# A change to a kernel

A Trainium2 kernel in Tile. Each change is traced through the code before it is run; then its result is given, and at the end why.

## The inputs

From the reference program:

~~~python
D_MODEL = 1024
BATCH = 1
SEQ = 512
DEPTH = 2
CHUNK = 64
Q_BLOCK = 128
N_MIXERS = 4
HEAD_DIM = 64
GW = D_MODEL // N_MIXERS
HG = GW // HEAD_DIM
CG = GW // HG
DQ = HEAD_DIM // 2
RW_DECAY_RANK = 32
RW_A_RANK = 32
RW_GATE_RANK = 64
RW_GN_EPS = 64e-5
SG_CHUNK = 128
D_FF = 2816
FFN_CONV = 3
ROPE_THETA = 10000.0
EPS = 1e-6
NEG_INF = -1e30
A_SIZES = [GW, GW, GW, RW_DECAY_RANK, RW_A_RANK, RW_GATE_RANK]
B_SIZES = [GW, GW, GW]
C_SIZES = [GW, GW]
D_SIZES = [GW, GW, GW, HG]
GROUP_COLS = [sum(A_SIZES), sum(B_SIZES), sum(C_SIZES), sum(D_SIZES)]
N_IN = sum(GROUP_COLS)
DEPTH_2 = 1
GRID_W = 64
CTX_LEN = 256
N_MIXERS_2 = 2
GLA_HEADS = 4
GLA_KDIM = D_MODEL // 2
GLA_VDIM = D_MODEL
GLA_KHEAD = GLA_KDIM // GLA_HEADS
GLA_VHEAD = GLA_VDIM // GLA_HEADS
GLA_GATE_RANK = 16
GLA_GATE_NORM = 16.0
GLA_CHUNK = 64
POOL_WINDOWS = (2, 4, 8, 16)
POOL_GROUP = D_MODEL // len(POOL_WINDOWS)
N_EXPERTS = 16
N_EXPERT_GROUPS = 4
TOP_K = 2
D_EXPERT = D_MODEL // 2
def setup_inputs(seed=0):
    out = dict(first_inputs(seed))
    for name, value in second_inputs(seed + 1).items():
        if name != "x":
            out[name + "_2"] = value
    return out
def setup_inputs(seed=0):
    import zlib
    import numpy as np
    out = dict(_drawn_inputs(seed))
    spreads = {}
    factors = {'rw_a0': 4.173,
     'rw_k_k': 22.183,
     'rw_k_a': 3.582,
     'rw_ln_g': 4.36,
     'rw_ln_b': 8.0,
     'df_lam_q1': 8.0,
     'df_lam_k1': 7.702,
     'df_lam_q2': 3.647,
     'df_lam_k2': 2.998,
     'df_q_g': 8.0,
     'df_k_g': 5.031,
     'df_sub_g': 2.764,
     'sg_b': 3.221,
     'sg_ln_g': 4.397,
     'sg_ln_b': 7.712,
     'fx_q_g': 5.176,
     'fx_k_g': 8.0,
     'ffn_conv_b': 3.388,
     'c_ctx_2': 3.059,
     'norm1_g_2': 3.927,
     'gla_b_gate_2': 2.702,
     'gla_norm_g_2': 16.006,
     'final_g_2': 8.61,
     'norm2_g_2': 8.0,
     'b_router_2': 6.357}
    for name, (base, spread) in spreads.items():
        noise = np.random.default_rng([zlib.crc32(name.encode()), seed]).standard_normal(out[name].shape)
        drawn = base * np.exp(spread * noise) if base else spread * noise
        out[name] = jnp.asarray(drawn.astype(out[name].dtype))
    for name, factor in factors.items():
        out[name] = (out[name] * factor).astype(out[name].dtype)
    return out
~~~

## The kernel

This version passes the check below. Parts that the changes do not touch are left out, as marked.

~~~python
import math
from contextlib import ExitStack, contextmanager
import ml_dtypes
import numpy as np
import concourse.bass as bass
import concourse.tile as tile
from concourse import mybir
import concourse._compat as _compat
def _quiet(msg, *args, **kwargs):
    pass
_compat.warn_once_per_call_stack = _quiet
_compat.log.warn_once_per_call_stack = _quiet
# ... lines 13 to 21 left out
S = 512
NT = S // P
D = 1024
KC = D // P
# ... lines 26 to 30 left out
D_FF = 2816
FT = D_FF // P
# ... lines 33 to 37 left out
WB = 3
# ... lines 39 to 48 left out
    same = (s // 64) == (t // 64)
# ... lines 50 to 76 left out
class Engine:
    def __init__(self, net, eng):
        self._net, self._eng = net, eng
# ... lines 80 to 89 left out
class Core:
    def __init__(self, net, nc):
        for e in ("tensor", "vector", "scalar", "gpsimd", "sync"):
            setattr(self, e, Engine(net, getattr(nc, e)))
# ... lines 94 to 96 left out
def weave(*parts, rounds=None, others=False):
    parts = [[g, n, 0] for g, n in parts]
    first, last = parts[0], parts[-1]
    while parts and not (others and parts == [first]):
        for x in sorted(parts, key=lambda q: q[2] / q[1]):
            x[2] += 1
            try:
                if next(x[0]):
                    x[2] -= 1
                    continue
            except StopIteration:
                parts.remove(x)
            break
        if rounds and last[2] > rounds:
            return
class Modulation:
    def __init__(self, net, w, b, parts, rows):
        self.net, self.w, self.b, self.parts = net, w, b, parts
# ... lines 115 to 117 left out
    def step(self, shared=False):
        net = self.net
        nc = net.nc
        if self.bias is None:
            self.bias = net.columns(net.gp, "modb", [("b", 48, [(self.b.rearrange("(r p) -> r p", p=P), 0)])], 2)["b"]
        if self.ready:
            r, accs = self.ready
            ps = net.mm_ps()
            net.unordered(ps)
            for j, (_, _, acc) in enumerate(accs):
                for i in range(4):
                    nc.tensor.matmul(ps[:, 4 * j + i:4 * j + i + 1], acc[:, i * P:(i + 1) * P], net.ones1, start=True, stop=True)
# ... lines 130 to 135 left out
        accs = [(c, out, net.t(net.gp, [P, S], F32, "gacc", 2)) for c, last, out in self.parts if r < last]
        for k in range(KC):
            if net.idle_weights:
                tag = ("whi", "wlo")[k % 2]
                raw = net.t(net.wp, [P, 1024], F32, tag, WB)[:, :S]
            else:
                raw = net.t(net.gp, [P, S], F32, "gw", 2)
# ... lines 143 to 154 left out
class Net:
    def __init__(self, tc, ctx, A):
# ... lines 157 to 162 left out
        self.wp = ctx.enter_context(tc.tile_pool(name="weights", bufs=2))
        self.hp = ctx.enter_context(tc.tile_pool(name="hidden", bufs=1))
        self.lp = ctx.enter_context(tc.tile_pool(name="layer", bufs=1))
        self.gp = ctx.enter_context(tc.tile_pool(name="modulations", bufs=1))
# ... lines 167 to 185 left out
        self.ones32 = self.t(self.cp, [P, 32], F32, "ones32")
        nc.vector.memset(self.ones32, 1.0 / D)
# ... lines 188 to 194 left out
    def t(self, pool, shape, dt, tag, bufs=None):
        self.n += 1
        kw = {} if bufs is None else {"bufs": bufs}
# ... lines 198 to 202 left out
    def first_write(self, out, r):
        name = getattr(getattr(out, "tensor", None), "name", None) or getattr(out, "name", None)
        tag = self.pending.pop(name, None)
        if tag is None or not self.straight:
# ... lines 207 to 212 left out
    def block_pools(self, i):
        old = self.sp, self.lp
        with self.tc.tile_pool(name=f"small{i}", bufs=2) as self.sp, self.tc.tile_pool(name=f"layer{i}", bufs=1) as self.lp:
            yield
        self.sp, self.lp = old
    def mm_ps(self):
        return self.t(self.ps, [P, S], F32, "mm", MM)
    def sm_ps(self):
        return self.t(self.ps, [P, S], F32, "sm", SM)
    def sa_ps(self):
        return self.t(self.ps, [P, S], F32, "sa", SA)
# ... lines 224 to 227 left out
    def kb(self, n=S):
        return self.scratch("kb", n)
# ... lines 230 to 245 left out
    def columns(self, pool, tag, rows, bufs=None):
# ... lines 247 to 250 left out
        rt = self.t(self.gp, [P, P], F32, "colrows", 1)
        for name, r, aps in rows:
            where[name] = (o, r)
            for ap, c0 in aps:
                nc.sync.dma_start(rt[o:o + r, c0:c0 + ap.shape[-1]], ap)
            o += r
        ps = self.sm_ps()
        nc.tensor.transpose(ps[:, :n], rt[:n, :], self.ident[:n, :n])
# ... lines 259 to 261 left out
    def a_lora(self, mp, lo):
        nc = self.nc
        th = self.t(mp, [P, S], F32, "a_th")
        nc.scalar.activation(th[0:32], lo[0:32], AF.Tanh)
        nc.scalar.copy(th[32:64], lo[32:64])
        nc.scalar.activation(th[64:P], lo[64:P], AF.Tanh, scale=0.5)
        nc.vector.tensor_scalar(th[64:P], th[64:P], 0.5, 0.5, op0=OP.mult, op1=OP.add)
        return th
    def mixer_a(self, pool, jj, r, k, v, th, prm, lora, lng, lnb, done):
        nc, c = self.nc, self.c
        T = lambda shape, tag, bufs=None, dt=F32: self.t(pool, shape, dt, "a_" + tag, bufs)
        f = lambda name: self.ka()
        big = self.t(self.hp, [P, 8 * S], F32, "X", 1)
        piece = lambda i, n=1: big[:, i * S:(i + n) * S]
        col = lambda name: prm[name][:, jj:jj + 1]
# ... lines 277 to 281 left out
        sq = f("sq")
        nc.scalar.activation(sq, k, AF.Square, scale=col("k_k"))
        pss = self.sa_ps()
        for n in range(NT):
            nc.tensor.matmul(pss[:, 2 * n:2 * n + 2], sq[:, n * P:(n + 1) * P], c["head2"], start=True, stop=True)
# ... lines 287 to 292 left out
        pz = self.sa_ps()
# ... lines 294 to 305 left out
        pa = self.sa_ps()
# ... lines 307 to 309 left out
        pb = self.sa_ps()
# ... lines 311 to 334 left out
        pbo = self.sa_ps()
# ... lines 336 to 340 left out
        TK, W = (T([P, NT, P], x) for x in ("TK", "W"))
        for src, dst, sc in ((beta, btm, -1.0), (kh, htm, None), (v, vtm, None)):
            pt = self.sa_ps()
            for n in range(NT):
                nc.tensor.transpose(pt[:, n * P:(n + 1) * P], src[:, n * P:(n + 1) * P], self.ident)
            if sc is None:
                nc.scalar.copy(dst.rearrange("p n u -> p (n u)"), pt)
            else:
                nc.scalar.activation(dst.rearrange("p n u -> p (n u)"), pt, AF.Copy, scale=sc)
            yield
        pg = self.sa_ps()
# ... lines 352 to 355 left out
        for q in range(2):
# ... lines 357 to 359 left out
            pt = self.sa_ps()
# ... lines 361 to 366 left out
            for b in range(2):
                p3 = self.sa_ps()
# ... lines 369 to 377 left out
            for src, d0, d1, sgn in ((beta, abk, abr, -1.0), (kh, akk, akr, 1.0)):
                for b in range(2):
                    p1 = self.sa_ps()
# ... lines 381 to 388 left out
            pv = self.sa_ps()
# ... lines 390 to 398 left out
        for q in range(2):
# ... lines 400 to 402 left out
            pk = self.sa_ps()
# ... lines 404 to 409 left out
            pw = self.sa_ps()
# ... lines 411 to 420 left out
        for cc in range(8):
            n, o = cc // 2, (cc % 2) * 64
            tk = slice(o, o + 64)
            if cc:
                for b in range(2):
                    bs = slice(b * 64, (b + 1) * 64)
                    pw = self.sa_ps()
                    nc.tensor.matmul(pw[tk, :64], TK[bs, n, tk], ST[cc - 1][bs, :], start=True, stop=True)
                    nc.vector.tensor_add(W[tk, n, bs], pw[tk, :64], W[tk, n, bs])
            if cc < 7:
                po = self.sa_ps()
# ... lines 432 to 446 left out
            for b in range(2):
                py = self.sa_ps()
# ... lines 449 to 485 left out
        N, T = (both[:, i * 256:(i + 1) * 256] for i in range(2))
# ... lines 487 to 501 left out
    def a_inverse(self, q, anT):
        nc = self.nc
        T = lambda: self.ka().rearrange("p (h u) -> p h u", h=HG)
# ... lines 505 to 510 left out
        for li in range(len(LEVELS)):
            last = li == len(LEVELS) - 1
            px = self.sa_ps()
# ... lines 514 to 518 left out
            if not last:
                pn = self.sa_ps()
                for h in range(HG):
                    nc.tensor.matmul(pn[:, h * P:(h + 1) * P], ut[:, h], xx[:, h], start=True, stop=True)
            pu = self.sa_ps()
# ... lines 524 to 530 left out
    def group_rms(self, x, groups, width, tag):
        nc = self.nc
        sq = self.kb(groups * width)
        nc.scalar.activation(sq, x, AF.Square)
        ss = self.t(self.sp, [P, groups], F32, tag + "ss")
        nc.vector.tensor_reduce(ss, sq.rearrange("p (g w) -> p g w", w=width), axis=AX.X, op=OP.add)
# ... lines 537 to 571 left out
    def to_rows(self, x, out, scale=1.0):
        nc = self.nc
        pt = self.mm_ps()
# ... lines 575 to 577 left out
    def softmax(self, ps, N, mx, lsum, p):
        nc = self.nc
        nc.vector.tensor_reduce(mx, ps[:, :N], axis=AX.X, op=OP.max, negate=True)
# ... lines 581 to 584 left out
        for kb in range(nb):
# ... lines 586 to 591 left out
        for kb in range(nb):
            nc.tensor.matmul(po[64 * z:64 * z + 64, :P], v[:, kb], pT[:, kb * P:(kb + 1) * P], start=(kb == 0), stop=(kb == nb - 1))
    def b_lambda(self, pool, lams, lambda_init):
# ... lines 595 to 598 left out
        nc.vector.tensor_reduce(ls, pr, axis=AX.X, op=OP.add)
# ... lines 600 to 604 left out
    def b_attend(self, i, qkT, v, nlam, oT):
# ... lines 606 to 611 left out
        for h in range(HG):
            ps = []
            for s in range(2):
                u = 2 * h + s
                b, j = 32 * (u % 4), u // 4
                pq = self.sm_ps()
                nc.tensor.matmul(pq[:, :N], qkT[b:b + 32, j, qs], qkT[b:b + 32, 2 + j, :N], start=True, stop=False)
                nc.tensor.matmul(pq[:, N - 64:N], self.halfb[b:b + 1], self.negb[b:b + 1], start=False, stop=True)
                p = self.kp()
                self.softmax(pq, N, mx[:, u:u + 1], lsum[:, u:u + 1], p)
# ... lines 622 to 633 left out
    def b_norm(self, oT, g, hi, lo):
        nc = self.nc
        pss = self.sm_ps()
        for j in range(2):
            sq = self.kp()
            nc.scalar.activation(sq, oT[:, j], AF.Square)
            for n in range(NT):
                o = 8 * j + 2 * n
                nc.tensor.matmul(pss[:, o:o + 2], sq[:, n * P:(n + 1) * P], self.c["head2"], start=True, stop=True)
# ... lines 643 to 645 left out
        for j in range(2):
# ... lines 647 to 652 left out
            self.split_act(oT[:, j], hi[:, j], lo[:, j])
    def c_weights(self, sgw):
        nc = self.nc
        pt = self.mm_ps()
# ... lines 657 to 662 left out
    def mixer_c(self, m, x, wT, lng, lnb, sgb, out):
# ... lines 664 to 680 left out
        pc = self.mm_ps()
# ... lines 682 to 714 left out
    def d_attend(self, i, qkT, v, parts, oT):
# ... lines 716 to 721 left out
        for h in range(HG):
            b, j = 64 * (h % 2), h // 2
            pq = self.sm_ps()
            nc.tensor.matmul(pq[:, :N], qkT[b:b + 64, j, qs], qkT[b:b + 64, 2 + j, :N], start=True, stop=False)
            nc.tensor.matmul(pq[:, :N], self.ones3[b:b + 3], parts[b:b + 3, h, :N], start=False, stop=False)
            nc.tensor.matmul(pq[:, N - P:N], self.identb, self.causb, start=False, stop=True)
            p = self.kp()
            self.softmax(pq, N, mx[:, h:h + 1], lsum[:, h:h + 1], p)
# ... lines 730 to 737 left out
    def w_split(self, ap):
# ... lines 739 to 742 left out
        for k0 in range(0, K, per):
            k = min(per, K - k0)
            raw = self.t(self.wp, [P, 1024], F32, "wraw", WB)
            hi = self.t(self.wp, [P, 1024], F32R, "whi", WB)
            lo = self.t(self.wp, [P, 1024], F32R, "wlo", WB)
            v = lambda x: x[:, :k * n].rearrange("p (a b) -> p a b", a=k)
            nc.sync.dma_start(v(raw), ap[k0 * P:(k0 + k) * P].rearrange("(k p) n -> p k n", p=P))
            nc.scalar.copy(hi[:, :k * n], raw[:, :k * n])
            nc.vector.tensor_sub(lo[:, :k * n], raw[:, :k * n], hi[:, :k * n].bitcast(F32))
            his += [v(hi)[:, i] for i in range(k)]
            los += [v(lo)[:, i] for i in range(k)]
# ... lines 754 to 757 left out
        mm(ps, w[0], x[1], start=False, stop=False)
        mm(ps, w[1], x[0], start=False, stop=stop)
    def second_params(self):
        A = self.A
        v = lambda ap: [(ap.rearrange("(r p) -> r p", p=P), 0)]
        return self.columns(self.lp, "prm_2", [
            ("norm1_g", 8, v(A["norm1_g_2"][0])), ("norm2_g", 8, v(A["norm2_g_2"][0])),
            ("gla_b", 8, [(A["gla_b_gate_2"][0].rearrange("z (r p) -> (z r) p", p=P), 0)]),
            ("gla_g", 2, v(A["gla_norm_g_2"][0]))])
    def cond(self, aps):
        nc = self.nc
        m = len(aps)
        rt = self.t(self.gp, [P, P], F32, "colrows", 1)
        for i, ap in enumerate(aps):
            nc.sync.dma_start(rt[i * KC:(i + 1) * KC], ap.rearrange("(r p) -> r p", p=P))
        nc.scalar.activation(rt[:m * KC], rt[:m * KC], AF.Silu)
        ps = self.sm_ps()
        nc.tensor.transpose(ps[:, :m * KC], rt[:m * KC], self.ident[:m * KC, :m * KC])
# ... lines 776 to 789 stand in the diff
        pc = self.sm_ps()
        for n in range(nt):
            nc.tensor.matmul(pc[:, n:n + 1], ev[:, n * P:(n + 1) * P], self.c32, start=True, stop=True)
        ss = self.t(self.sp, [P, nt], F32, tag + "ss")
        nc.vector.tensor_scalar(ss, pc[:, :nt], EPS, None, op0=OP.add)
        rs = self.rsqrt(ss, nt, tag + "rs")
        pb = self.sm_ps()
# ... lines 797 to 807 stand in the diff
            nc.scalar.activation(hi[:, kc, :ntok], u[:, :ntok], AF.Identity, bias=sh[:, kc:kc + 1])
            nc.vector.scalar_tensor_tensor(lo[:, kc, :ntok], u[:, :ntok], sh[:, kc:kc + 1], hi[:, kc, :ntok].bitcast(F32),
                                           op0=OP.add, op1=OP.subtract)
    def split_act(self, src, hi, lo, scale=None):
        nc = self.nc
        if scale is None:
            nc.scalar.copy(hi, src)
            nc.vector.tensor_sub(lo, src, hi.bitcast(F32))
        else:
            nc.scalar.activation(hi, src, AF.Copy, scale=scale)
            nc.vector.scalar_tensor_tensor(lo, src, scale, hi.bitcast(F32), op0=OP.mult, op1=OP.subtract)
    def project_rows(self, w, h, m, ntok=S, skip=None):
        ps = self.mm_ps()
        for kc in range(KC):
            if kc == skip:
                continue
            self.mm3(ps[:, :ntok], (w[0][kc][:, m * P:(m + 1) * P], w[1][kc][:, m * P:(m + 1) * P]),
                     (h[0][:, kc, :ntok], h[1][:, kc, :ntok]), kc == 0, kc == KC - 1)
        return ps
    def project_tokens(self, w, h, n, ps, c0, cols):
        sl = slice(n * P, (n + 1) * P)
        for kc in range(KC):
            self.mm3(ps[:, c0:c0 + cols], (h[0][:, kc, sl], h[1][:, kc, sl]), (w[0][kc][:, :cols], w[1][kc][:, :cols]),
                     kc == 0, kc == KC - 1)
    def wcols(self, w, c0, cols):
        return self.w_split(w[:, c0:c0 + cols])
    def new_x(self):
        return self.t(self.hp, [P, 8 * S], F32, "X", 1).rearrange("p (k u) -> p k u", k=KC)
    def residual(self, X, m, ps, g, src=None):
        src = X[:, m] if src is None else src
        self.nc.vector.scalar_tensor_tensor(X[:, m], ps, g, src, op0=OP.mult, op1=OP.add)
    def layer_params(self, l, pool):
# ... lines 840 to 842 left out
        rows = [("norm1_g", 8, v("norm1_g")), ("norm2_g", 8, v("norm2_g")), ("mu", 7, v("rw_mu")),
# ... lines 844 to 846 left out
        prm = self.columns(pool, "prm", rows)
        cw = lambda k: [(A["ffn_conv"][l, k].rearrange("(r p) -> r p", p=P), 0)]
        prm.update(self.columns(pool, "prm1", [("cw0", 44, cw(0)), ("cw1", 44, cw(1))]))
        prm.update(self.columns(pool, "prm2", [("cw2", 44, cw(2)), ("cb", 44, v("ffn_conv_b"))]))
        nc.vector.tensor_scalar(prm["sub_g"], prm["sub_g"], 1.0 - self.lambda_init(l), None, op0=OP.mult)
        nc.vector.tensor_scalar(prm["fxq"], prm["fxq"], HD ** -0.5, None, op0=OP.mult)
        return prm
# ... lines 854 to 860 left out
    def mix(self, l, h, prm, mp, new_y, mods):
# ... lines 862 to 874 left out
        for i, nm in enumerate(("df_lam_q1", "df_lam_k1", "df_lam_q2", "df_lam_k2")):
            nc.sync.dma_start(lams[:, i], A[nm][l].unsqueeze(0).to_broadcast([P, DQ]))
# ... lines 877 to 881 left out
        nc.vector.tensor_scalar(omu, prm["mu"], -1.0, 1.0, op0=OP.mult, op1=OP.add)
        pa = {}
        def a_tile(m, wv, wm):
# ... lines 885 to 887 left out
            nc.vector.scalar_tensor_tensor(t[:, 1:], ps[:, :S - 1], prm["mu"][:, m:m + 1], t[:, 1:], op0=OP.mult, op1=OP.add)
# ... lines 889 to 893 left out
        def by_token(c0, use):
            wv = self.wcols(w, c0, GW)
            for m in range(2):
                ps = self.mm_ps()
# ... lines 898 to 905 left out
        new_qk = lambda: self.t(mp, [P, 4, S], F32, "qk", 2)
        y = {}
        def a_done(j):
            pt = self.mm_ps()
# ... lines 910 to 912 left out
        def mixer_a(j):
            while 4 + j not in pa:
                yield True
            yield from self.mixer_a(mp, j, pa[j], pa[2 + j], pa[4 + j], th, prm, lora, lng, lnb, lambda r: y.update({j: r}))
# ... lines 917 to 929 left out
        def d_project():
            yield from values(2688, vD)
            yield from by_token(2176, lambda m, ps: self.d_qk(0, m, ps, prm["fxq"], qkD))
            yield from by_token(2432, lambda m, ps: self.d_qk(1, m, ps, prm["fxk"], qkD))
            pf = self.mm_ps()
            wf = self.wcols(w, 2944, HG)
            for kc in range(KC):
                self.mm3(pf[:HG], (wf[0][kc], wf[1][kc]), (h[0][:, kc], h[1][:, kc]), kc == 0, kc == KC - 1)
# ... lines 938 to 960 left out
        def close():
            nonlocal yT
            yT = new_y()
# ... lines 964 to 968 left out
            self.b_norm(yb, prm["sub_g"], yT[0][:, 2:4], yT[1][:, 2:4])
# ... lines 970 to 973 left out
        def most_out():
            for j in range(2):
                self.split_act(yd[:, j], yT[0][:, 6 + j], yT[1][:, 6 + j])
            for m in range(KC):
                if m % 4 == 0:
                    part.append(new_qk())
                if m % 2 == 0:
                    wo = self.wcols(A["w_out"][l], m * P, 256)
                xo = self.kb()
                nc.sync.dma_start(xo, self.xd[:, m])
                ps = self.project_rows(wo, yT, m % 2, skip=1)
                nc.vector.scalar_tensor_tensor(part[-1][:, m % 4], ps, mods[:, 16 + m:17 + m], xo, op0=OP.mult, op1=OP.add)
                yield
        part = []
        a_steps = then(lambda: mixer_a(0), lambda: mixer_a(1))
        weave((a_steps, 2), (b_project(), 1), rounds=6)
        weave((a_steps, W_A), (then(b_mix, d_mix), W_D), (then(d_project, lambda: a_pair(1), c_mix, close), W_P),
              *([(self.filling(FILL[l]), FILL[l])] if FILL[l] else []), others=True)
# ... lines 992 to 1004 stand in the diff
        act = []
        def conv(ps, m, tag):
            t = self.kb()
            nc.scalar.activation(t, ps, AF.Identity, scale=prm["cw2"][:, m:m + 1], bias=prm["cb"][:, m:m + 1])
# ... lines 1009 to 1014 stand in the diff
                a = conv(self.project_rows(self.wcols(up, i * P, P), h, 0), i, "f_a")
                g = conv(self.project_rows(self.wcols(up, D_FF + i * P, P), h, 0), FT + i, "f_g")
                nc.scalar.activation(g, g, AF.Silu)
                nc.vector.tensor_mul(a, a, g)
                hi = self.t(fp, [P, S], F32R, "f_hi", 12)
                lo = self.t(fp, [P, S], F32R, "f_lo", 12)
                self.split_act(a, hi, lo)
                act.append((hi, lo))
                if i % 2:
                    self.fill(1)
            for m in range(KC):
                w = self.w_split(down[k0 * P:k1 * P, m * P:(m + 1) * P])
                ps = self.mm_ps()
# ... lines 1028 to 1033 stand in the diff
                self.later.pop(0)
    def filling(self, n):
        for _ in range(n):
            self.fill(1, True)
            yield
    def need(self, mod):
        while mod.step():
            pass
        if mod in self.later:
# ... lines 1043 to 1048 stand in the diff
            self.idle_weights = l == 0
            self.need(parts[0])
            self.idle_weights = False
# ... lines 1052 to 1069 stand in the diff
            xt = self.t(self.wp, [P, 1024], F32, "wraw", WB)
            nc.sync.dma_start(xt[:, :D], src[n * P:(n + 1) * P, :])
            for q in range(2):
                pt = self.sm_ps()
                for k in range(4):
                    nc.tensor.transpose(pt[:, k * P:(k + 1) * P], xt[:, (4 * q + k) * P:(4 * q + k + 1) * P], self.ident)
                nc.vector.tensor_copy(X[:, 4 * q:4 * q + 4, n * P:(n + 1) * P], pt.rearrange("p (k u) -> p k u", k=4))
    def gla_low(self, h, wga, ntok, tag):
        nc = self.nc
        ps = self.mm_ps()
        for kc in range(KC):
            self.mm3(ps[:64, :ntok], (wga[0][:, kc], wga[1][:, kc]), (h[0][:, kc, :ntok], h[1][:, kc, :ntok]), kc == 0, kc == KC - 1)
        low = self.t(self.mp, [P, ntok], F32, tag, 1)
        nc.scalar.copy(low[:64], ps[:64, :ntok])
        return low
    def gla_gate(self, low, wgb, bg, hd, z, ntok, out, chunk):
        nc = self.nc
        ps = self.mm_ps()
        r = slice(32 * z, 32 * z + 16)
        b = bg[:, 4 * z + hd:4 * z + hd + 1]
        nc.tensor.matmul(ps[:, :ntok], wgb[r, hd * P:(hd + 1) * P], low[r], start=True, stop=True)
        m, e = self.kb(ntok), self.kb(ntok)
        nc.vector.tensor_scalar(m, ps[:, :ntok], b, 0.0, op0=OP.add, op1=OP.min)
        nc.scalar.activation(e, ps[:, :ntok], AF.Abs, bias=b)
# ... lines 1094 to 1098 left out
        for c in range(ntok // chunk):
# ... lines 1100 to 1102 left out
    def gla_context(self, T, w, wga, wgb, bg, mods, g, S0):
# ... lines 1104 to 1106 left out
        nc.vector.scalar_tensor_tensor(gs, mods[:, 8:16], 1.0, g, op0=OP.add, op1=OP.mult)
        ss = self.t(self.sp, [P, NC, 2], F32, "gc_ss")
        rows = {}
        for n in range(NC):
            for q in range(2):
                x = rows[n, q] = T([P, S], f"qd{n}" if q else f"kt{n}")
                nc.sync.dma_start(x, A["ctx_2"][0, n * P:(n + 1) * P, q * S:(q + 1) * S])
                nc.scalar.activation(self.kb(), x, AF.Square, accum_out=ss[:, n, q:q + 1])
# ... lines 1115 to 1122 left out
        for k2 in range(KC // 2):
            pt = self.mm_ps()
            for i in range(2):
                kc = 2 * k2 + i
                for n in range(NC):
                    nc.tensor.transpose(pt[:, (2 * i + n) * P:(2 * i + n + 1) * P], rows[n, kc // 4][:, (kc % 4) * P:(kc % 4 + 1) * P], self.ident)
            u = self.kb()
            for i in range(2):
                kc = 2 * k2 + i
                ui, pi = u[:, i * 256:(i + 1) * 256], pt[:, i * 256:(i + 1) * 256]
                nc.vector.tensor_scalar(ui, pi, gs[:, kc:kc + 1], mods[:, kc:kc + 1], op0=OP.mult, op1=OP.add)
                nc.scalar.activation(hc[:, 0, kc], ui, AF.Copy)
                nc.vector.tensor_sub(hc[:, 1, kc], ui, hc[:, 0, kc].bitcast(F32))
            yield
        hc = (hc[:, 0], hc[:, 1])
        low = self.gla_low(hc, wga, 2 * P, "g_lowc")
        vC = [[T([P, S], f"qd{n}" if q else f"kt{n}") for q in range(2)] for n in range(NC)]
        for q in range(2):
            for c0 in range(0, S, 256):
                wv = self.wcols(w, 1024 + q * S + c0, 256)
                ps = self.mm_ps()
# ... lines 1144 to 1148 left out
        for hd in range(4):
            wk = self.wcols(w, 512 + hd * P, P)
# ... lines 1151 to 1154 left out
            gates = [self.gla_gate(low, wgb, bg, hd, z, 256, pre[z], 256) for z in range(2)]
            for g_ in gates:
                next(g_)
            for g_ in gates:
                run(g_)
            yield
            for z in range(2):
                p = pre[z]
                ex = self.kb()
                kd = ex[:, 256:]
                ex = ex[:, :256]
                if z == 0:
                    nc.vector.tensor_scalar(ex, p[:, 0, 1:], p[:, 0, 256:257], -1.0, op0=OP.subtract, op1=OP.mult)
                nc.scalar.activation(ex, ex if z == 0 else p[:, 0, :256], AF.Exp, scale=1.0 / 16)
                nc.vector.tensor_mul(kd, kT, ex)
                pt = self.sm_ps()
                for n in range(NC):
                    nc.tensor.transpose(pt[:, n * P:(n + 1) * P], kd[:, n * P:(n + 1) * P], self.ident)
                kt = self.kb(256)
                nc.scalar.copy(kt, pt[:, :256])
                pu = self.sm_ps()
                o = (hd % 2) * 256
                for n in range(NC):
# ... lines 1178 to 1184 stand in the diff
        with tc.tile_pool(name="gla", bufs=1) as gp:
            T = lambda shape, tag, bufs=1, dt=F32: self.t(gp, shape, dt, "g_" + tag, bufs)
            S0 = {(hd, z): T([P, 256], f"S0{hd}{z}") for hd in range(4) for z in range(2)}
            self.mp, self.bufs = gp, dict(kb=8)
            raw = self.kb().rearrange("p (k u) -> p k u", k=KC)
            nc.gpsimd.memset(raw, 0.0)
            for z in range(2):
                nc.sync.dma_start(raw[:, :, 32 * z:32 * z + 16], A["gla_w_gate_a_2"][0, z].rearrange("(k p) r -> p k r", p=P))
            wga = (T([P, KC, 64], "wgah", 1, F32R), T([P, KC, 64], "wgal", 1, F32R))
            nc.scalar.copy(wga[0], raw)
            nc.vector.tensor_sub(wga[1], raw, wga[0].bitcast(F32))
            wgb = T([P, S], "wgb")
            for z in range(2):
                nc.sync.dma_start(wgb[32 * z:32 * z + 16], A["gla_w_gate_b_2"][0, z])
            L = {}
            qk = {}
            def head_inputs(hd):
                q, k = T([P, S], "q", 2), T([P, S], "k", 2)
                pre = [T([P, NT, P + 1], f"pre{z}", 2) for z in range(2)]
                qk[hd] = q, k, pre
                ps = self.project_rows(self.wcols(w, hd * P, P), L["h"], 0)
                nc.scalar.activation(q, ps, AF.Copy, scale=P ** -0.5)
                yield
                ps = self.project_rows(self.wcols(w, 512 + hd * P, P), L["h"], 0)
                nc.scalar.copy(k, ps)
                yield
                gates = [self.gla_gate(L["low"], wgb, bg, hd, z, S, pre[z], P) for z in range(2)]
                for g in gates:
                    next(g)
                for g in gates:
                    run(g)
                yield
            def values(off, c0, use):
                wv = self.wcols(w, off + c0, 256)
                for m in range(2):
                    ps = self.mm_ps()
                    for n in range(2):
                        self.project_tokens(wv, L["h"], 2 * m + n, ps, n * 256, 256)
                    use(m, ps.rearrange("p (n u) -> p n u", n=2), slice(c0, c0 + 256))
# ... lines 1224 to 1230 stand in the diff
                yield
                vt = L["v"] = self.t(self.hp, [P, 8 * S], F32, "X", 1).rearrange("p (n u) -> p n u", n=NT)
# ... lines 1233 to 1239 stand in the diff
                    yield from values(2048, hd * 256, lambda m, ps, cs: nc.scalar.activation(rt[:, 2 * m:2 * m + 2, cs], ps, AF.Silu))
                    if hd:
                        yield from head_inputs(hd)
            run(ahead(0))
            for hd in range(4):
                weave((ahead(hd + 1), 5), (self.gla_head(gp, hd, *qk[hd], L["v"], rt, S0), 14))
            yT = (self.t(self.hp, [P, KC, S], F32R, "hhi", 1), self.t(self.hp, [P, KC, S], F32R, "hlo", 1))
            for kt in range(KC):
                pt = self.sm_ps()
# ... lines 1249 to 1255 stand in the diff
                xo = self.kb()
# ... lines 1257 to 1263 stand in the diff
        f, b = pre
        es = slice(hd * 256, (hd + 1) * 256)
        sc = 1.0 / 16
        t4 = lambda x: x.rearrange("p (n u) -> p n u", n=NT)
        bc = lambda x: x.to_broadcast([P, NT, P])
        kt, qd, dc = [], [], []
        for z in range(2):
            ek, eq = self.kb(), self.kb()
            p = pre[z]
            tot = p[:, :, P:P + 1]
            if z == 0:
                nc.vector.tensor_sub(t4(ek), bc(tot), p[:, :, 1:])
                nc.scalar.activation(ek, ek, AF.Exp, scale=sc)
                nc.scalar.activation(t4(eq), p[:, :, 1:], AF.Exp, scale=sc)
            else:
                nc.scalar.activation(t4(ek), p[:, :, :P], AF.Exp, scale=sc)
                nc.vector.tensor_sub(t4(eq), bc(tot), p[:, :, :P])
                nc.scalar.activation(eq, eq, AF.Exp, scale=sc)
            d = self.t(self.sp, [P, NT], F32, f"g_dc{z}")
            nc.scalar.activation(d, p[:, :, P], AF.Exp, scale=sc)
# ... lines 1284 to 1296 left out
        qk = self.kb()
        nc.gpsimd.tensor_mul(qk, q, k)
        m = P // 2
        while m:
# ... lines 1301 to 1313 left out
            nc.scalar.activation(ek, ek, AF.Exp, scale=sc)
            nc.scalar.activation(eq, eq, AF.Exp, scale=sc)
# ... lines 1316 to 1330 left out
        for n in range(NT):
            nc.tensor.matmul(pd[:, n:n + 1], qk[:, n * P:(n + 1) * P], self.ones1, start=True, stop=True)
# ... lines 1333 to 1339 left out
        for i in range(NT):
            for z in range(2):
                n = i if z == 0 else NT - 1 - i
                if i == 0:
                    st[z, n] = S0[hd, z]
# ... lines 1345 to 1353 left out
        for h2 in range(2):
            po = self.sm_ps()
            ss = self.t(self.sp, [P, 2], F32, "g_ss")
            for i in range(2):
# ... lines 1358 to 1363 left out
                nc.scalar.activation(self.kb(256), o, AF.Square, accum_out=ss[:, i:i + 1])
            nc.vector.tensor_scalar(ss, ss, 1.0 / 256, EPS, op0=OP.mult, op1=OP.add)
            rs = self.rsqrt(ss, 2, "g_rs")
            for i in range(2):
                n = 2 * h2 + i
                nc.vector.scalar_tensor_tensor(rt[:, n, es], po[:, i * 256:(i + 1) * 256], rs[:, i:i + 1], rt[:, n, es],
# ... lines 1370 to 1373 left out
    def route(self, mp, h2):
        nc, A = self.nc, self.A
        NE = self.NE
        T = lambda shape, tag, bufs=1, dt=F32: self.t(mp, shape, dt, "r_" + tag, bufs)
# ... lines 1378 to 1380 left out
        pl = self.mm_ps()
        for kc in range(KC):
            nc.tensor.matmul(pl[:NE], wr[:, kc], h2[:, kc], start=(kc == 0), stop=(kc == KC - 1))
# ... lines 1384 to 1388 left out
        W = NT * NE
# ... lines 1390 to 1395 left out
        red = lambda out, x, op=OP.max: nc.vector.tensor_reduce(out, x, axis=AX.X, op=op)
# ... lines 1397 to 1412 left out
        def first_max(x, w, tag):
# ... lines 1414 to 1417 left out
            rb = rank[:, :w].unsqueeze(1).to_broadcast([P, NT, w])
            tt(oh, oh, rb, op=OP.mult)
            red(m, oh)
            tt(oh, rb, m.unsqueeze(2).to_broadcast([P, NT, w]), op=OP.is_equal)
# ... lines 1422 to 1522 left out
        T = lambda tg, dt=F32: self.t(mp, [P, w], dt, tag + tg, 1)
# ... lines 1524 to 1540 left out
    def expert_block(self, mp, w1, w3, w2, gi, yi, g, g2, done):
        nc = self.nc
        T = lambda shape, tag, bufs=2, dt=F32: self.t(mp, shape, dt, "e_" + tag, bufs)
        def units(ap, rows):
            k = rows // P
            v = lambda x: x.rearrange("p (k n) -> p k n", k=k)
            for r in range(0, ap.shape[0], rows):
                raw = self.raws[self.units % len(self.raws)]()
                self.units += 1
                hi = self.t(self.wp, [P, 1024], F32R, "whi", WB)
                lo = self.t(self.wp, [P, 1024], F32R, "wlo", WB)
                src = ap[r:r + rows].rearrange("(k p) n -> p k n", p=P)
                if 14 + WB < self.units <= len(self.raws):
                    self.tc.add_manual_dep(nc.gpsimd.dma_start(v(raw), src).ins, got.ins.name, NOSYNC, reason="tokens first")
                else:
                    nc.sync.dma_start(v(raw), src)
                nc.scalar.copy(hi, raw)
                nc.vector.tensor_sub(lo, raw, hi.bitcast(F32))
                for i in range(k):
                    yield v(hi)[:, i], v(lo)[:, i]
        def turned(x, k0, src):
# ... lines 1562 to 1564 left out
            hi, lo = (v[:, k0:k0 + 4].rearrange("p k u -> p (k u)") for v in x)
            nc.scalar.copy(hi, pt)
            nc.vector.tensor_sub(lo, pt, hi.bitcast(F32))
# ... lines 1568 to 1574 left out
        for w in (w1, w3):
            p = self.mm_ps()
            for k, x in enumerate(units(w, 256)):
                self.mm3(p, (hT[0][:, k], hT[1][:, k]), x, k == 0, k == KC - 1)
            ps.append(p)
            if w is w1:
                yield
        a = T([P, S], "a")
        nc.scalar.activation(a, ps[0], AF.Silu)
        nc.vector.tensor_mul(a, a, ps[1])
        yield
        aT = T([P, 4, P], "aTh", 2, F32R), T([P, 4, P], "aTl", 2, F32R)
        turned(aT, 0, a)
        py = [self.sa_ps() for _ in range(2)]
        for k, x in enumerate(units(w2, P)):
            for q in range(2):
                self.mm3(py[q], (aT[0][:, k], aT[1][:, k]), [v[:, q * S:(q + 1) * S] for v in x], k == 0, k == 3)
        yo = T([P, D], "yo")
        for q in range(2):
            yq = yo[:, q * S:(q + 1) * S]
            nc.scalar.activation(yq, py[q], AF.Copy, scale=g)
            nc.gpsimd.tensor_tensor(yq, yq, g2[q], op=OP.mult)
# ... lines 1597 to 1603 stand in the diff
            self.mp, self.bufs = mp, dict(kb=3)
# ... lines 1605 to 1611 stand in the diff
                nc.scalar.activation(h2[:, kc], u, AF.Identity, bias=mods[:, 24 + kc:25 + kc])
            def by_token(src, n, dst):
                for q in range(2):
                    pt = self.sm_ps()
                    for k in range(4):
                        nc.tensor.transpose(pt[:, k * P:(k + 1) * P], src[:, 4 * q + k, n * P:(n + 1) * P], self.ident)
                    nc.scalar.copy(dst[:, q * S:(q + 1) * S], pt)
            xr = self.t(self.hp, [P, 8 * S], F32, "hlo", 1).rearrange("p (n u) -> p n u", n=NT)
            for n in range(NT):
                by_token(X, n, xr[:, n])
            r = self.route(mp, h2)
            for n in range(NT):
                hr = self.t(mp, [P, D], F32, "e_yo", 2)
                by_token(h2, n, hr)
                nc.sync.dma_start(self.hrows[n * P:(n + 1) * P, :], hr)
            g2 = [self.t(self.gp, [P, S], F32, "gw", 2) for _ in range(2)]
            fg = [self.t(self.gp, [P, S], F32, "gacc", 2) for _ in range(2)]
            for q in range(2):
                pt = self.sm_ps()
                for k in range(4):
                    m = 40 + 4 * q + k
                    nc.tensor.transpose(pt[:, k * P:(k + 1) * P], mods[:, m:m + 1].to_broadcast([P, P]), self.ident)
# ... lines 1634 to 1636 left out
            spare = [self.t(self.hp, [P, 8 * S], F32, tag, 1) for tag in ("X", "hhi")]
# ... lines 1638 to 1668 left out
            ahead = groups()
            known, x0 = next(ahead), None
            def blocks():
                nonlocal known, x0
                for e in range(NE):
                    yield self.expert_block(mp, A["w_gate_e_2"][0, e], A["w_up_e_2"][0, e], A["w_down_e_2"][0, e], *where[e], g2, apart)
                    if e + 2 >= known:
                        known = next(ahead, NE + 2)
# ... lines 1677 to 1679 left out
            def extra(b):
                ev = tc.nc.sync.value_load(r["inti"][0:1, b:b + 1], min_val=0, max_val=NE - 1)
                w = [A[nm][0, bass.ds(ev, 1)].rearrange("o k n -> (o k) n") for nm in ("w_gate_e_2", "w_up_e_2", "w_down_e_2")]
                return self.expert_block(mp, *w, *(x0 if b == 0 else extra_places(b)), g2, apart if b == 0 else lambda st: None)
            last = None
            for x in blocks():
                next(x)
                if last:
                    next(last)
                next(x)
# ... lines 1690 to 1700 left out
            for n in range(NT):
# ... lines 1702 to 1707 left out
                nc.scalar.activation(y[1], y[0], AF.Square, accum_out=ss)
# ... lines 1709 to 1711 left out
                    yq = y[0][:, q * S:(q + 1) * S]
                    nc.vector.scalar_tensor_tensor(yq, yq, rs, fg[q], op0=OP.mult, op1=OP.mult)
                nc.sync.dma_start(out[n * P:(n + 1) * P, :], y[0])
_SKIP = ("pool_w_2", "pool_b_2", "pool_scale_2")
def network(tc, A, out):
    with ExitStack() as ctx:
        net = Net(tc, ctx, A)
        X = net.new_x()
        ct, c2, cc = net.cond([A["c"][0], A["c_2"][0], A["c_ctx_2"]])
        m0, m1, ma, mc = (net.t(net.gp, [P, 48], F32, f"mods_{i}") for i in "01ac")
        W, b = A["ada_w"], A["ada_b"]
        mods = [(m0, [Modulation(net, W[0], b[0], [(ct, 48, m0)], (0, 16)), Modulation(net, W[0], b[0], [(ct, 48, m0)], (16, 48))]),
                (m1, [Modulation(net, W[1], b[1], [(ct, 48, m1)], (0, 48))])]
        second = Modulation(net, A["w_mod_2"][0], A["b_mod_2"][0], [(c2, 48, ma), (cc, 16, mc)], (0, 48))
        net.later = [m for _, ms in mods for m in ms] + [second]
        with net.block_pools(1):
            net.load_x(A["x"][0], X, S)
            zero = net.t(net.wp, [P, 1024], F32, "wraw", WB)
# ... lines 1730 to 1741 stand in the diff
    nc = bacc.Bacc("TRN2", target_bir_lowering=False, num_devices=1)
    data = {k: np.ascontiguousarray(v) for k, v in inputs.items() if k not in _SKIP}
    data.update(c_f=CF, c_i=CI, c_b=CB)
    arrays, A = {}, {}
    for k, v in data.items():
        arrays[f"in_{k}_dram"] = v
        A[k] = nc.dram_tensor(f"in_{k}_dram", v.shape, mybir.dt.from_np(v.dtype), kind="ExternalInput").ap()
    out = nc.dram_tensor("out_0_dram", (1, S, D), mybir.dt.float32, kind="ExternalOutput").ap()
    with tile.TileContext(nc) as tc:
        network(tc, A, out[0])
    r = run_bass_kernel_spmd(nc, [arrays], core_ids=[0])
    return r.results[0]["out_0_dram"]
~~~

## The check

Each version is built for the chip and then run in the instruction-level simulator with its race detector on. The run must end, and the outputs must be finite and agree with the reference within bounds. A version can fail by a data race, a semaphore race, a deadlock, NaN or inf, wrong values, a read of memory that it has not written, or a refusal by the build. The simulator fills memory that was never written with NaN and refuses most reads of bytes that still belong to an earlier tile. Tile gives a tile its slot at its first write; tiles of one tag take their slots in the order in which the code first writes them, while other ready work may be reordered; a deadlock over slots is found when the kernel is built.

## Change 1, to the kernel above

~~~diff
--- before.py
+++ after.py
@@ -776,14 +776,15 @@
         ct = self.t(self.gp, [P, m * KC], F32, "ct")
         nc.vector.tensor_copy(ct, ps[:, :m * KC])
         return [ct[:, i * KC:(i + 1) * KC] for i in range(m)]
-    def rms_rows(self, x, ntok, tag="nm"):
-        nc = self.nc
-        pq = self.mm_ps()
-        for kc in range(KC):
-            g = kc % 4
-            sq = self.kb()
-            nc.scalar.activation(sq[:, :ntok], x[:, kc, :ntok], AF.Square)
-            nc.tensor.matmul(pq[32 * g:32 * g + 32, :ntok], self.ones32, sq[:, :ntok], start=(kc < 4), stop=(kc >= 4))
+    def squares(self, x, kc, pq):
+        nc = self.nc
+        sq = self.kb()
+        nc.scalar.activation(sq, x, AF.Square)
+        g = kc % 4
+        nc.tensor.matmul(pq[32 * g:32 * g + 32], self.ones32, sq, start=(kc < 4), stop=(kc >= 4))
+    def rms_rows(self, pq, tag="nm"):
+        nc = self.nc
+        ntok = S
         ev = self.kb()
         nc.scalar.copy(ev[:, :ntok], pq[:, :ntok])
         nt = ntok // P
@@ -797,11 +798,12 @@
         for n in range(nt):
             nc.tensor.transpose(pb[:, n * P:(n + 1) * P], rs[:, n:n + 1].to_broadcast([P, P]), self.ident)
         return pb
-    def norm_mod(self, x, ntok, g, sc, sh, hi, lo):
+    def norm_mod(self, x, pq, g, sc, sh, hi, lo):
         nc = self.nc
         gs = self.t(self.sp, [P, KC], F32, "ngs")
         nc.vector.scalar_tensor_tensor(gs, sc, 1.0, g, op0=OP.add, op1=OP.mult)
-        rb = self.rms_rows(x, ntok)
+        rb = self.rms_rows(pq)
+        ntok = S
         for kc in range(KC):
             u = self.kb()
             nc.vector.scalar_tensor_tensor(u[:, :ntok], x[:, kc, :ntok], gs[:, kc:kc + 1], rb[:, :ntok], op0=OP.mult, op1=OP.mult)
@@ -992,13 +994,14 @@
         weave((a_steps, W_B), (most_out(), 8))
         wo = self.w_split(A["w_out"][l][P:2 * P])
         a_done(1)
-        X = self.new_x()
+        X, pq = self.new_x(), self.sa_ps()
         for m in range(KC):
             ps = self.mm_ps()
             ms = slice(m * P, (m + 1) * P)
             self.mm3(ps, (wo[0][0][:, ms], wo[1][0][:, ms]), (yT[0][:, 1], yT[1][:, 1]), True, True)
             self.residual(X, m, ps, mods[:, 16 + m:17 + m], part[m // 4][:, m % 4])
-        return X
+            self.squares(X[:, m], m, pq)
+        return X, pq
     def ffn(self, l, h, prm, fp, X, mods):
         nc, A = self.nc, self.A
         up, down = A["ffn_up"][l], A["ffn_down"][l]
@@ -1009,6 +1012,7 @@
             nc.vector.scalar_tensor_tensor(t[:, 1:], ps[:, :S - 1], prm["cw1"][:, m:m + 1], t[:, 1:], op0=OP.mult, op1=OP.add)
             nc.vector.scalar_tensor_tensor(t[:, 2:], ps[:, :S - 2], prm["cw0"][:, m:m + 1], t[:, 2:], op0=OP.mult, op1=OP.add)
             return t
+        pq = self.sa_ps()
         for k0, k1 in ((0, 12), (12, FT)):
             nk = k1 - k0
             for i in range(k0, k1):
@@ -1028,6 +1032,9 @@
                 for k in range(nk):
                     self.mm3(ps, (w[0][k], w[1][k]), act[k0 + k], k == 0, k == nk - 1)
                 self.residual(X, m, ps, mods[:, 40 + m:41 + m])
+                if k1 == FT:
+                    self.squares(X[:, m], m, pq)
+        return pq
     def fill(self, n, shared=False):
         for _ in range(n):
             if self.later and not self.later[0].step(shared):
@@ -1043,6 +1050,7 @@
             self.later.remove(mod)
     def first_block(self, X, mods):
         tc, nc, A = self.tc, self.nc, self.A
+        pq = None
         for l in range(DEPTH):
             prm = self.layer_params(l, self.lp)
             cols, parts = mods[l]
@@ -1052,18 +1060,22 @@
             with tc.tile_pool(name=f"mix{l}", bufs=1) as mp:
                 self.mp, self.bufs = mp, dict(ka=7, kb=4, kp=4, m4=5)
                 hh = (self.t(self.hp, [P, KC, S], F32R, "hhi", 1), self.t(self.hp, [P, KC, S], F32R, "hlo", 1))
-                self.norm_mod(X, S, prm["norm1_g"], cols[:, 8:16], cols[:, 0:8], *hh)
+                if pq is None:
+                    pq = self.sa_ps()
+                    for kc in range(KC):
+                        self.squares(X[:, kc], kc, pq)
+                self.norm_mod(X, pq, prm["norm1_g"], cols[:, 8:16], cols[:, 0:8], *hh)
                 new_y = lambda: (self.t(self.hp, [P, KC, S], F32R, "hhi", 1), self.t(self.hp, [P, KC, S], F32R, "hlo", 1))
                 nc.sync.dma_start(self.xd, X)
-                X = self.mix(l, hh, prm, mp, new_y, cols)
+                X, pq = self.mix(l, hh, prm, mp, new_y, cols)
             for m in parts:
                 self.need(m)
             with tc.tile_pool(name=f"ffn{l}", bufs=1) as fp:
                 self.mp, self.bufs = fp, dict(kb=6)
                 hh = (self.t(self.hp, [P, KC, S], F32R, "hhi", 1), self.t(self.hp, [P, KC, S], F32R, "hlo", 1))
-                self.norm_mod(X, S, prm["norm2_g"], cols[:, 32:40], cols[:, 24:32], *hh)
-                self.ffn(l, hh, prm, fp, X, cols)
-        return X
+                self.norm_mod(X, pq, prm["norm2_g"], cols[:, 32:40], cols[:, 24:32], *hh)
+                pq = self.ffn(l, hh, prm, fp, X, cols)
+        return X, pq
     def load_x(self, src, X, ntok):
         nc = self.nc
         for n in range(ntok // P):
@@ -1178,7 +1190,7 @@
                     nc.tensor.matmul(pu[:, :256], kt[:, n * P:(n + 1) * P], vC[n][hd // 2][:, o:o + 256], start=(n == 0), stop=(n == NC - 1))
                 nc.vector.tensor_copy(S0[hd, z], pu[:, :256])
             yield
-    def gla(self, X, mods, mods_c, cols, new_x):
+    def gla(self, X, pq, mods, mods_c, cols, new_x):
         nc, A, tc = self.nc, self.A, self.tc
         w = A["gla_w_in_2"][0]
         bg = cols["gla_b"]
@@ -1224,7 +1236,7 @@
                     yield
             def start():
                 h = (self.t(self.hp, [P, KC, S], F32R, "hhi", 1), self.t(self.hp, [P, KC, S], F32R, "hlo", 1))
-                self.norm_mod(X, S, cols["norm1_g"], mods[:, 8:16], mods[:, 0:8], *h)
+                self.norm_mod(X, pq, cols["norm1_g"], mods[:, 8:16], mods[:, 0:8], *h)
                 nc.sync.dma_start(self.xd, X)
                 L["h"] = h
                 L["low"] = self.gla_low(h, wga, S, "g_low")
@@ -1233,7 +1245,9 @@
                 yield from head_inputs(0)
                 for c0 in range(0, D, 256):
                     yield from values(1024, c0, lambda m, ps, cs: nc.scalar.copy(vt[:, 2 * m:2 * m + 2, cs], ps))
-            weave((self.gla_context(T, w, wga, wgb, bg, mods_c, cols["norm1_g"], S0), 18), (start(), 12))
+            tokens = start()
+            next(tokens)
+            weave((self.gla_context(T, w, wga, wgb, bg, mods_c, cols["norm1_g"], S0), 18), (tokens, 11))
             rt = T([P, NT, D], "r")
             def ahead(hd):
                 if hd < 4:
@@ -1249,7 +1263,7 @@
                 for n in range(NT):
                     nc.tensor.transpose(pt[:, n * P:(n + 1) * P], rt[:, n, kt * P:(kt + 1) * P], self.ident)
                 self.split_act(pt, yT[0][:, kt], yT[1][:, kt], cols["gla_g"][:, kt % 2:kt % 2 + 1])
-            X = new_x()
+            X, pq = new_x(), self.sa_ps()
             for m in range(KC):
                 if m % 2 == 0:
                     wo = self.wcols(A["gla_w_out_2"][0], m * P, 256)
@@ -1257,7 +1271,8 @@
                 nc.sync.dma_start(xo, self.xd[:, m])
                 ps = self.project_rows(wo, yT, m % 2)
                 self.residual(X, m, ps, mods[:, 16 + m:17 + m], xo)
-        return X
+                self.squares(X[:, m], m, pq)
+        return X, pq
     def gla_head(self, gp, hd, q, k, pre, vt, rt, S0):
         nc = self.nc
         T = lambda shape, tag, bufs=1, dt=F32: self.t(gp, shape, dt, "g_" + tag, bufs)
@@ -1597,7 +1612,7 @@
         done(nc.gpsimd.indirect_dma_start(out=self.ybuf, out_offset=bass.IndirectOffsetOnAxis(ap=yi, axis=0), in_=yo, in_offset=None,
                                           bounds_check=2 * S - 1, oob_is_err=False))
         yield
-    def moe(self, X, mods, cols, out):
+    def moe(self, X, pq, mods, cols, out):
         nc, A, tc = self.nc, self.A, self.tc
         NE = self.NE
         with tc.tile_pool(name="moe", bufs=1) as mp:
@@ -1605,7 +1620,7 @@
             h2 = self.t(self.hp, [P, KC, S], F32, "hhi", 1)
             gs = self.t(self.sp, [P, KC], F32, "ngs")
             nc.vector.scalar_tensor_tensor(gs, mods[:, 32:40], 1.0, cols["norm2_g"], op0=OP.add, op1=OP.mult)
-            rb = self.rms_rows(X, S)
+            rb = self.rms_rows(pq)
             for kc in range(KC):
                 u = self.kb()
                 nc.vector.scalar_tensor_tensor(u, X[:, kc], gs[:, kc:kc + 1], rb, op0=OP.mult, op1=OP.mult)
@@ -1730,12 +1745,12 @@
             net.nc.vector.memset(zero, 0.0)
             for x in (net.t_d, net.u_d):
                 net.nc.sync.dma_start(x[:, :P, :].rearrange("h p u -> p h u"), zero.rearrange("p (h u) -> p h u", h=8))
-            X = net.first_block(X, mods)
+            X, pq = net.first_block(X, mods)
         with net.block_pools(2):
             net.need(second)
             cols = net.second_params()
-            X = net.gla(X, ma, mc, cols, net.new_x)
-            net.moe(X, ma, cols, out)
+            X, pq = net.gla(X, pq, ma, mc, cols, net.new_x)
+            net.moe(X, pq, ma, cols, out)
 def kernel(**inputs):
     import concourse.bacc as bacc
     from concourse.bass_utils import run_bass_kernel_spmd
~~~

### Trace

1. Hunks in order.
   - `rms_rows` loses its square loop. New `squares(x, kc, pq)` takes a `kb` slot, squares on ScalarE, and does one matmul into 32 partitions of `pq`.
   - `norm_mod` takes `pq` in place of `ntok`.
   - `mix` takes `pq` from tag `sa`, calls `squares` after each residual, and returns `X, pq`.
   - `ffn` takes an `sa` tile, fills it on the second half only, and returns it.
   - `first_block` threads `pq`, and builds it for layer 0.
   - `gla` takes `pq`, runs `start()` to its first yield before the weave, and makes a new `pq` for `moe`.
   - `moe` and `network` pass it on.

2. Shapes in `squares`. `sq = self.kb()` is [128, 512]. `X[:, m]` of the view `"p (k u) -> p k u"` is [128, 512]. `pq[32 * g:32 * g + 32]` is [32, 512] fp32, 2 KiB per partition, one whole bank. `ones32` is [128, 32], so M is 32 and K is 128. The operands match the removed code with ntok = 512: the stationary and moving operands are in SBUF, the output is in PSUM, and ScalarE reads SBUF. These are legal.

3. Accumulation. kc = 0: g = 0, start true. kc = 3: g = 3, start true. kc = 4: g = 0, start false, stop true. kc = 7: g = 3, the same. Does the start of g = 1 clear the bits of g = 0? The Trainium skill's PSUM page gives the cleared zone as the bank times the 32-partition quadrants written, so M = 32 at partition 32g clears only quadrant g. Other matmuls now fall between these (the output projection, for example), but they go to `mm` tiles, which are other banks. All four quadrants are written twice before `nc.scalar.copy(ev[:, :ntok], pq[:, :ntok])`, so no NaN partition is read there.

4. Does each later square see the final X? In `mix`, `self.residual(X, m, ...)` writes X[:, m] once, then `squares` reads it. In `ffn` the loop over (0, 12) and (12, 22) adds twice. `if k1 == FT:` has FT = 2816/128 = 22, so only the second pass squares. For m = 0 and m = 7 the residual comes first in the code, and Tile orders ScalarE's read after VectorE's write. In `gla` the order is the same. The values equal those that the old loop computed.

5. Is an `sa` tile held across code that needs all `sa` slots? The value of SA is in lines left out. The lifetimes follow.
   - Layer 0: written just before `norm_mod` and read there; `mixer_a` comes later.
   - `mix` end: `weave((a_steps, W_B), (most_out(), 8))` has no `rounds` or `others`, so it ends only when both parts are exhausted, and every `sa` tile of mixer A is taken before `pq`. Then `need(m)` runs `Modulation.step`, whose printed PSUM tile is `net.mm_ps()`, and the FFN's `norm_mod` reads `pq`.
   - `ffn`: `pq = self.sa_ps()` is made at the top but gets its slot at its first write, in the last m loop. The other printed FFN lines use `mm_ps`, and `sm_ps` through `fill` and `columns`.
   - Layer 1: between the write and the read stand `layer_params` (through `columns`, `sm_ps`) and `need` (`mm_ps`).

   So no other printed `sa` write falls between a `pq`'s first write and its read. Even a single slot would do.

6. From `first_block` into `gla`: `need(second)` uses `mm`, and `second_params` uses `sm`. `gla` then has `project_rows` and `gla_gate` on `mm`, with `gla_context` on `mm` and `sm`. The read is in `start()` before any of them. The `gla` `pq` runs from the output loop to `moe`, whose `rms_rows(pq)` precedes `route` and the experts' `py = [self.sa_ps() for _ in range(2)]`. The `ps` pool is not opened inside the blocks printed, whereas `sq` lives in the mixer's pool; its last reader is a matmul, and the pool's release depends on that accessor.

7. Closures. `start` reads `X` and `pq` from `gla`, which later rebinds both in `X, pq = new_x(), self.sa_ps()`. Could `start` see the new tile? `next(tokens)` runs it to its first `yield`, past `norm_mod` and `nc.sync.dma_start(self.xd, X)`, long before the rebinding. In `first_block`, `self.norm_mod(X, pq, ...)` runs before `X, pq = self.mix(...)`. The names are right at each call.

8. The reordered start. Formerly the weave picked `gla_context` first on the tie 0/18 against 0/12; now `start` goes first. Its first segment needs `wga`, written above it, and the tags `hhi`, `hlo`, `kb`, `ngs` and `g_low`. The FFN's `hh` has no printed reader left by then. `h` stays live for the whole weave in both versions, so the context cannot have depended on `hhi` or `hlo` being free. `vt`, on tag `X`, is first written after the first yield; X's readers, the norm and the DMA to `xd`, stand before it. The lines that allocate `hc` are left out. Whatever tag it has, it already coexisted with `h` and `vt`. The yield consumed by `next` matches the weight going from 12 to 11, which sets pace only.

9. `kb` slots. In `mix` there are 4: the final loop takes one `sq` per m, and the `xo` tiles of `most_out` precede it. In `ffn` there are 6, with one `sq` per m, and the `conv` tiles are already consumed by `split_act`. In `gla` there are 8, two per trip (`xo`, `sq`). Each `sq` is freed by its matmul, which needs only the `pq` slot and X[:, m]. Could TensorE stand before a residual that it must feed? The order is projection m, residual m, square m, matmul m, projection m+1. Each depends only on earlier items, so no cycle forms.

10. Bank sharing. PE writes `pq` and ScalarE reads it once. Two live tiles never share a bank, and Tile orders the read after the eighth matmul. The freed `mm` slot only relieves that tag. No added SBUF tag appears.

11. Weighing. No fault was found. The riskiest new access is the `sa` accumulator held from `ffn` through layer parameters, and from block 1 into `gla`. It is closed by the printed users there being `mm` and `sm` only, and by `next(tokens)` reading it first. What remains is the unseen bookkeeping in `first_write` and the unseen context lines. The forecast is that the check passes.

Verdict before the run: it passes the check (chance of passing: 89 in 100).

### Result

The version deadlocked.

~~~text
DeadlockException: Deadlock detected!
Tile g_prec_2950_15032 (needed by I-15050, InstMemset from kernel.py::85) is waiting for a slot of tag 'g_prec' of pool 'gla' (bufs=2); all of that tag's slots are held by g_prec_2928_14900, g_prec_2929_14901.
Tile g_pre0_3159_16246 (needed by I-16402, InstMemset from kernel.py::85) is waiting for a slot of tag 'g_pre0' of pool 'gla' (bufs=2); all of that tag's slots are held by g_pre0_2849_14267, g_pre0_3069_15797.
Tile g_pre1_3160_16247 (needed by I-16409, InstMemset from kernel.py::85) is waiting for a slot of tag 'g_pre1' of pool 'gla' (bufs=2); all of that tag's slots are held by g_pre1_2850_14268, g_pre1_3070_15798.
Tile whi_2891_14510 (needed by I-14513, InstTensorCopy from kernel.py::85) is waiting for a slot of tag 'whi' of pool 'weights' (bufs=3); all of that tag's slots are held by whi_2875_14411, whi_2878_14417, whi_2888_14504.
Tile wraw_2902_14679 (needed by I-14682, InstDMACopy from kernel.py::85) is waiting for a slot of tag 'wraw' of pool 'weights' (bufs=3); all of that tag's slots are held by wraw_2890_14509, wraw_2894_14566, wraw_2897_14572.
If the tiles on a line above must be live at the same time, raise bufs= for their tag or give some of them another tag.
  line 1765, in kernel: with tile.TileContext(nc) as tc:
~~~

## Trying a fix

`whi_2891` needs one of three slots (`WB = 3`), held by `whi_2875`, `whi_2878` and `whi_2888`. Numbering the tiles gives 2874 to 2880 to the first `values` trip of `start`, 2881 to 2893 to the context's first value pair, 2894 to 2900 to its second, and 2901 to the `mm` tile for m = 1. 2875 and 2878 stay until that m = 1 is computed. Tile 2901 is first written after 2900, whose weights come behind `whi_2891`: a cycle. `wraw_2902` and the `pre` tiles pile up behind it. `next(tokens)` and `(tokens, 11)` set it off: 6/18 < 4/11 puts context steps 6 and 7 inside one trip. With 12 from the start, only step 8 falls there; its `mm` tile starts from one weight slot. A repair must restore that interleaving; restoring the call does so without more memory.

~~~diff
--- before.py
+++ after.py
@@ -1246,7 +1246,5 @@
                 for c0 in range(0, D, 256):
                     yield from values(1024, c0, lambda m, ps, cs: nc.scalar.copy(vt[:, 2 * m:2 * m + 2, cs], ps))
-            tokens = start()
-            next(tokens)
-            weave((self.gla_context(T, w, wga, wgb, bg, mods_c, cols["norm1_g"], S0), 18), (tokens, 11))
+            weave((self.gla_context(T, w, wga, wgb, bg, mods_c, cols["norm1_g"], S0), 18), (start(), 12))
             rt = T([P, NT, D], "r")
             def ahead(hd):
~~~

The weave again has the order of the passing kernel, with one context value pair between the first m = 0 and m = 1. The carried `pq` now stays live over the context's first step. Printed context code uses `mm` and `sm`, and the two `py` accumulators imply at least two `sa` slots, so an unseen user there should still fit. `start` reads `X` and `pq` before they are rebound. A later fault, hidden until now in the output loop or `moe`, remains possible but unlikely. Chance of passing: 88 in 100.

The patched version passed the check.

The pass confirms that the pacing was the fault and that the residual squares may stay; the patched version was not run on a chip. It cures the fault and gives up only the head start of `start()`. Assigning 2881 to 2900 to two context pairs leans on left-out lines 1115 to 1122 and 1144 to 1148, which the try did not say. The try's "A repair must restore that interleaving" is too strict: any repair that breaks the wait of `whi_2891` on the second half would do, such as more slots for `whi` and `wlo` where memory allows. The `yield` inside `for m in range(2)` of `values` stays sensitive to pacing.

## Why change 1 failed

The deciding rule is the check's: a tile gets its slot at its first write, and tiles of one tag are first written in code order. That `mm` is such a tag in this cycle is read from the code; the message does not name it. Before the change, the pacing let only one context step fall between the two halves that share `wv`, and that protected these lines.

On a chip. The build stops while the instructions are being ordered, so no program exists and nothing reaches a chip.

The trace in hindsight. Step 8 went wrong: "The yield consumed by `next` matches the weight going from 12 to 11, which sets pace only." Pace fixes code order, and code order fixes the order of first writes in `whi` and `mm`. The trace never ran `weave` past its first pick, nor listed the tiles held at each `yield`.

Counting would have shown the risk. The `yield` inside the `m` loop, `wv` read by both halves, `WB = 3` and the 1024-column units are all printed, and the picks follow from the two weights. Which context steps load weights is not printed in full, so before the run that part could be suspected but not settled.

Step 9 looked only at `kb` and concluded that "no cycle forms". That holds for the residual loop but left the weights in the weave unvisited, and step 11 inherited the gap. The patched version keeps the `pq` changes of steps 2 to 6 and passes.

To carry over. When a change moves a step or alters a weight in an interleaving of generators, replay the old and new order and count, at each `yield`, the tiles still held in tags the other generator also writes. Include first-write order in the tag that would release them.
